# A change to a kernel

A Trainium2 kernel in raw Bass. Each change is traced through the code before it is run; then its result is given, and at the end why.

## The inputs

From the reference program:

~~~python
D_MODEL = 1024
BATCH = 1
SEQ = 512
DEPTH = 2
EPS = 1e-6
GRID_W = 64
D_MIX = D_MODEL
HEAD_DIM = 64
ATT_HEADS = (D_MIX // 2) // HEAD_DIM
ATT_KV_HEADS = 2
ATT_GROUP = ATT_HEADS // ATT_KV_HEADS
ATT_WIDTH = ATT_HEADS * HEAD_DIM
KV_WIDTH = ATT_KV_HEADS * HEAD_DIM
ATT_SCALE = HEAD_DIM ** -0.5
Q_BLOCK = 128
ROPE_THETA = 10000.0
ROPE_AXIS_DIM = HEAD_DIM // 2
HGRN_WIDTH = D_MIX // 4
HGRN_DK = 64
HGRN_DV = 64
HGRN_HEADS = HGRN_WIDTH // HGRN_DV
HGRN_CHUNK = 16
CONV_WIDTH = D_MIX - ATT_WIDTH - HGRN_WIDTH
CONV_KERNEL = 31
CONV_PAD = (CONV_KERNEL - 1) // 2
D_FF = 4 * D_MODEL
IN_COLS = ATT_WIDTH + 2 * KV_WIDTH + 5 * HGRN_WIDTH + 2 * CONV_WIDTH
ROT_DIM = HEAD_DIM // 4
ROPE_THETA_2 = 500000.0
NORM_EPS = 1e-6
NEG_INF = -1e30
NSA_HEADS = 8
NSA_GROUPS = 2
NSA_HPG = NSA_HEADS // NSA_GROUPS
CMP_LEN = 32
CMP_STRIDE = 16
CMP_HIDDEN = 256
SLC_LEN = 64
SLC_TOPN = 8
WINDOW = 256
SB_HEADS = 8
GLA_HEADS = 4
GLA_DK = 64
GLA_DV = 128
GLA_RANK = 16
GLA_TAU = 16.0
def setup_inputs(seed=0):
    out = dict(first_inputs(seed))
    for name, value in second_inputs(seed + 1).items():
        if name != "x":
            out[name + "_2"] = value
    return out
def setup_inputs(seed=0):
    import zlib
    import numpy as np
    out = dict(_drawn_inputs(seed))
    spreads = {}
    factors = {'q_norm': 8.0,
     'k_norm': 8.0,
     'conv_b': 3.014,
     'conv_ln_b': 5.975,
     'norm_mix_2': 4.705,
     'b_gate_2': 8.0,
     'nsa_cmp_pos_k_2': 8.0,
     'nsa_cmp_pos_v_2': 17.612,
     'nsa_cmp_wk1_2': 3.882,
     'nsa_cmp_wk2_2': 3.671,
     'gla_b_alpha_2': 4.363,
     'gla_norm_2': 8.0,
     'fox_b_f_2': 46.613,
     'norm_ff_2': 3.64,
     'norm_final_2': 7.995}
    for name, (base, spread) in spreads.items():
        noise = np.random.default_rng([zlib.crc32(name.encode()), seed]).standard_normal(out[name].shape)
        drawn = base * np.exp(spread * noise) if base else spread * noise
        out[name] = jnp.asarray(drawn.astype(out[name].dtype))
    for name, factor in factors.items():
        out[name] = (out[name] * factor).astype(out[name].dtype)
    return out
~~~

## The kernel

This version passes the check below. Parts that the changes do not touch are left out, as marked.

~~~python
from contextlib import ExitStack
import numpy as np
import concourse.bass as bass
from concourse import mybir
F32 = mybir.dt.float32
F32R = mybir.dt.float32r
BF16 = mybir.dt.bfloat16
I32 = mybir.dt.int32
U8 = mybir.dt.uint8
ALU = mybir.AluOpType
ACT = mybir.ActivationFunctionType
AX_X = mybir.AxisListType.X
P = 128
T = 512
NT = T // P
D = 1024
NK = D // P
DEPTH = 2
HD = 64
EPS = 1e-6
UNIT = 1024
WB = 3
FF = 4 * D
# ... lines 24 to 27 left out
FB = FF // D
# ... lines 29 to 46 left out
for _name, _n in (("norm_mix", 8), ("norm_ff", 8), ("b_gate", 32), ("pe_k", 16), ("pe_v", 16), ("b_alpha", 2),
                  ("gla_norm", 1), ("fox_b", 1), ("final", 8)):
# ... lines 49 to 55 stand in the diff
GROUPS2 = [("nsa_in", [(8, 1)] * 11), ("stick_in", [(8, 1)] * 12), ("mix0", MIX),
           ("gla_in", [(8, 1)] * 12), ("mix1", MIX), ("fox_in", [(8, 1)] * 12), ("mix2", MIX),
# ... lines 58 to 74 stand in the diff
    x_in, consts_in, masks_in, rope_in, cmpmask_in, freq_in = (
        given[n] for n in ("x", "consts", "masks", "rope", "cmpmask", "freq"))
    vec1_in, vec2_in, w1_in, w2_in, pos_in, cmpw_in, cmpw2_in, alpha_in = (
        given[n] for n in ("vec1", "vec2", "stream1", "stream2", "positions", "cmpw", "cmpw2", "alpha"))
    ctx = ExitStack()
    with ctx:
        used = {}
        def sb(name, shape, dt=F32, scope=ctx):
            used[name] = used.get(name, 0) + 1
            name = f"{name}_{used[name]}"
            tile = scope.enter_context(nc.sbuf_tensor(name, shape, dt))
            rest = (-(int(np.prod(shape[1:])) * BYTES[dt]) // 32 * 32) % ALIGN
            if rest:
                scope.enter_context(nc.sbuf_tensor(f"{name}_pad", [P, rest], U8))
            return tile
        sems = []
        def sem(name):
            s = ctx.enter_context(nc.semaphore(name))
# ... lines 93 to 100 stand in the diff
        w_lo = sb("w_lo", [P, WB, UNIT], F32R)
        C = sb("C", [P, len(CONSTS), P])
        ident, ones, pair_ones, rot1, rot2, neg_tri, neg_ones = (C[:, i, :] for i in range(7))
# ... lines 104 to 113 left out
        pair = sb("pair", [P, 2, T])
        yt = sb("yt", [P, 2, T])
# ... lines 116 to 119 left out
        B = [banks[:, i, :] for i in range(6)]
        dve_chain, act_chain = sem("dve_chain"), sem("act_chain")
        consts_loaded, masks_loaded, rope_loaded, pos_loaded = (sem("consts_loaded"), sem("masks_loaded"),
                                                                sem("rope_loaded"), sem("pos_loaded"))
        x_loaded = [sem(f"x_loaded{i}") for i in range(2)]
# ... lines 125 to 130 stand in the diff
        out_split, conv_split = sem("out_split"), sem("conv_split")
        x_scaled, h_split, mid_ready = sem("x_scaled"), sem("h_split"), sem("mid_ready")
        attention_sems = [[sem(f"{n}_{i}") for n in ("s_ready", "max_ready", "exp_done", "p_normed", "pt_turned", "pt_ready",
                                                     "pv_done", "o_free")] for i in range(2)]
        v_turned, v_ready, p_scaled = sem("v_turned"), sem("v_ready"), sem("p_scaled")
        softplus_ready, rate_ready, key_ready, decay_summed = (sem("softplus_ready"), sem("rate_ready"), sem("key_ready"),
                                                               sem("decay_summed"))
        gap_ready, decay_ready, terms_ready, level_scored, level_kept = (
            sem("gap_ready"), sem("decay_ready"), sem("terms_ready"), sem("level_scored"), sem("level_kept"))
# ... lines 140 to 156 left out
        def up(s, n=1):
            total[s.num] = total.get(s.num, 0) + n
            return s
        def since(s):
            return begin.get(s.num, 0)
        def new_layer():
            begin.update(total)
        pe, act, dve, pool, sp = nc.tensor, nc.scalar, nc.vector, nc.gpsimd, nc.sync
# ... lines 165 to 167 left out
        def split_hi(u):
# ... lines 169 to 180 stand in the diff
        def wait_lo(eng, u):
            mine = by_dve(u)
            eng.wait_ge(lo_split_dve if mine else lo_split, sum(by_dve(x) == mine for x in range(u + 1)))
        def split_lo_dve(u):
# ... lines 185 to 216 stand in the diff
                self.operands = operands or (lambda nk: (hH, hL))
                self.tiles = [(u, t, x[5] + t) for u, x in enumerate(UNITS) if (x[0], x[2]) == (layer, group)
                              for t in range(x[4])]
                self.first = self.tiles[0][2]
                self.k = 0
            def some(self, tile, ks, ready, opens, closes):
                u, t, n = self.tiles[tile]
                _, _, _, nk, ntile, _ = UNITS[u]
# ... lines 225 to 229 left out
                for j, k in enumerate(ks):
                    ready(k)
                    c = k * ntile * P + t * P
                    wh, wl = w_hi[:, u % WB, c:c + P], w_lo[:, u % WB, c:c + P]
# ... lines 234 to 238 left out
            def products(self, count=None, ready=None, sums=None):
                for _ in range(len(self.tiles) if count is None else min(count, len(self.tiles))):
                    self.part(NK, ready, sums)
                    ready = sums = None
            def part(self, count, ready=None, sums=None):
                if self.tiles:
                    u, t, n = self.tiles[0]
                    _, _, _, nk, ntile, _ = UNITS[u]
                    H, Lo = self.operands(nk)
                    if self.k == 0:
                        wait_lo(pe, u)
                        if n >= 2:
                            pe.wait_ge(acc_free[n % 2], n // 2)
                    for k in range(self.k, min(nk, self.k + count)):
                        if ready:
                            ready(k)
                        c = k * ntile * P + t * P
                        wh, wl = w_hi[:, u % WB, c:c + P], w_lo[:, u % WB, c:c + P]
                        pe.matmul(acc[n % 2][:, :], wh, H[:, k, :], start=(k == 0), stop=False)
                        pe.matmul(acc[n % 2][:, :], wl, H[:, k, :], start=False, stop=False)
                        last = pe.matmul(acc[n % 2][:, :], wh, Lo[:, k, :], start=False, stop=(k == nk - 1))
                        if sums:
                            sums(k)
                    self.k = k + 1
                    if self.k == nk:
                        last.then_inc(acc_ready[n % 2], 1)
                        self.tiles.pop(0)
                        self.k = 0
            def evacuate(self, take, count=None):
                for _ in range(len(self.tiles) if count is None else min(count, len(self.tiles))):
                    u, _, n = self.tiles.pop(0)
                    dve.wait_ge(acc_ready[n % 2], n // 2 + 1)
                    take(n - self.first, acc[n % 2], acc_free[n % 2], n // 2 + 1)
                    if u + 2 < len(UNITS) and by_dve(u + 2):
                        split_lo_dve(u + 2)
            def split_ahead(self, count=None):
                for _ in range(len(self.tiles) if count is None else min(count, len(self.tiles))):
                    u, t, _ = self.tiles.pop(0)
                    if t == UNITS[u][4] - 1:
                        split_hi(u + WB)
# ... lines 279 to 309 left out
        def sum_squares(r, sq):
            if r:
                pe.wait_ge(rstd_ready, r)
            pe.wait_ge(sq_added, (NK - 1) * (r + 1))
            pe.matmul(B[0][:, :], ones, sq[:, 0, :], start=True, stop=True).then_inc(sq_summed, 1)
        def out_pe(layer, early, late, ready, out_tiles=None):
# ... lines 316 to 322 left out
        def out_act(layer, gains, y, sq):
            ahead = Group(layer, "out")
            first = ahead.first
# ... lines 326 to 332 left out
        def add_and_scale(r, tiles, y, hi, lo, sq, scaled=True):
            for k in range(NK + 1):
                if k < NK:
                    tiles.evacuate(add_to_x, 1)
                if k:
                    if scaled:
                        scale_dve(r, y, hi, lo, k - 1)
                    if scaled or k < NK:
                        add_square(r, sq, k - 1)
        def out_dve(layer, y, hi, lo, sq):
            add_and_scale(2 * layer + 1, Group(layer, "out"), y, hi, lo, sq)
        def h_ready(r):
            return lambda k: pe.wait_ge(h_split, NK * r + k + 1)
# ... lines 346 to 375 stand in the diff
            def added(k):
                n = first + k
                ahead.split_ahead(1)
                act.wait_ge(acc_free[n % 2], n // 2 + 1)
            if last:
# ... lines 381 to 388 stand in the diff
                dve.wait_ge(free, value)
# ... lines 390 to 404 stand in the diff
                (self.s_ready, self.max_ready, self.exp_done, self.p_normed, self.pt_turned, self.pt_ready, self.pv_done,
# ... lines 406 to 611 left out
        def turn_pe(tiles, base, turn_banks=TURN_BANKS):
# ... lines 613 to 625 left out
        class Recurrence:
# ... lines 627 to 673 left out
            def dve(self, run, q, ks, both, other=None, take=None, side=None):
                dve.tensor_scalar(self.refs[:, run, 0:self.dirs, 0:NT - 1], self.BB[run][:, :, P:T:P], -1.0, None, ALU.mult)\
                    .then_inc(up(refs_ready), 1)
                for s in range(self.n + 2):
# ... lines 678 to 687 left out
                    if 1 <= s <= self.n:
                        d, h = self.steps[s - 1]
                        if h:
# ... lines 691 to 693 left out
                            KK, QQ = (self.QK[:, (s - 1) % 2, i, :] for i in range(2))
# ... lines 695 to 759 left out
            def pe(self, run, q, both, other=None, side=None):
                for s in range(self.n):
# ... lines 762 to 774 left out
                    QQ, KK = (self.QK[:, s % 2, 1, :], self.QK[:, s % 2, 0, :]) if h else (q, both)
# ... lines 776 to 872 left out
        def angles_dve(k):
            turn = 2 * np.pi
            parts = [6.28125]
# ... lines 876 to 908 left out
        def next_gains(layer):
            if layer == LAYERS - 1:
                return None
            at = V1["norm_mix"] if layer + 1 < DEPTH else V2["norm_mix"]
            return vecs[(layer + 1) % 2][:, at:at + NK]
        def first_layer(layer):
            vec = vecs[layer % 2]
            new_layer()
            scope = ExitStack()
            with scope:
# ... lines 919 to 929 stand in the diff
                terms = sb("terms", [P, 6, T], F32, scope)
                phases = {}
                with ExitStack() as s1:
                    phases["att"] = dict(P=sb("probs", [P, 3, 2, T], F32, s1), PT=sb("probsT", [P, 2, NT, T], F32, s1),
# ... lines 934 to 947 left out
                att = PairAttention(attention_sems[0], passes, A["P"], A["PT"], A["stat"], None, 0, take_output=split_pair,
                                    p_scaled=p_scaled)
# ... lines 950 to 955 left out
                def on_tensor():
# ... lines 957 to 1030 left out
                            last.then_inc(up(conv_var), 1)
# ... lines 1032 to 1038 stand in the diff
                        r, d = i // 2, i % 2
                        f, t = Z[:, forget_at[d] + r, :], 3 * (i % 2)
                        n = FIRST_TILE[layer, "first_in"] + 4 + i
# ... lines 1042 to 1116 left out
                    att.act(side=conv_act)
                    for j in range(2):
                        act.wait_ge(conv_pre, since(conv_pre) + j + 1)
                        act.activation(conv_s[:, j, :], conv_c[:, j, :], ACT.Sigmoid).then_inc(up(conv_gate), 1)
# ... lines 1121 to 1127 stand in the diff
                                                SCALE, None, ALU.mult))
                    dve.wait_ge(rstd_ready, 2 * layer + 1)
                    def to_Z(first):
                        def take(i, a, free, value):
                            dve.tensor_tensor(Z[:, first + i, :], a[:, :], rstd[:, :], ALU.mult).then_inc(up(free), 1)
# ... lines 1133 to 1211 left out
                    def conv_dve(slot):
# ... lines 1213 to 1231 left out
                        if slot == CONV_NORM + 4:
                            dve.wait_ge(conv_rstd, since(conv_rstd) + 1)
                            for j in range(2):
                                g, b = V1["ln_g"] + j, V1["ln_b"] + j
                                link(dve, dve.tensor_tensor(conv_c[:, j, :], conv_c[:, j, :], tmp[:, :], ALU.mult))
                                dve.tensor_scalar(conv_c[:, j, :], conv_c[:, j, :], vec[:, g:g + 1], vec[:, b:b + 1],
                                                  ALU.mult, ALU.add).then_inc(up(conv_pre), 1)
                    att.dve(side=conv_dve)
                    for j in range(2):
                        dve.wait_ge(conv_gate, since(conv_gate) + 3 + j)
                        link(dve, dve.tensor_tensor(conv_c[:, j, :], conv_c[:, j, :], conv_s[:, j, :], ALU.mult))
                        link(dve, dve.tensor_copy(hH[:, 6 + j, :], conv_c[:, j, :]))
                        dve.tensor_tensor(hL[:, 6 + j, :], conv_c[:, j, :], hH[:, 6 + j, :], ALU.subtract)\
# ... lines 1245 to 1251 stand in the diff
                on_scalar()
                on_vector()
        stacked, cmp_loaded, blocks_ready, hidden_ready, hidden_gelu, cmp_made, cmp_taken, cmp_turned = (
            sem(n) for n in ("stacked", "cmp_loaded", "blocks_ready", "hidden_ready", "hidden_gelu", "cmp_made",
                             "cmp_taken", "cmp_turned"))
        mask_loaded = sem("mask_loaded")
        cmp_scored, cmp_shifted, cmp_exped, cmp_normed, cmp_flat, cmp_kept = (
            sem(n) for n in ("cmp_scored", "cmp_shifted", "cmp_exped", "cmp_normed", "cmp_flat", "cmp_kept"))
# ... lines 1260 to 1264 left out
        out_scaled, out_turned, out_copied, out_squared, out_rstd, out_normed, out_normed_act = (
            sem(n) for n in ("out_scaled", "out_turned", "out_copied", "out_squared", "out_rstd", "out_normed",
                             "out_normed_act"))
        gate_opened_nsa, y_split = sem("gate_opened_nsa"), sem("y_split")
        def second_layer(layer):
            vec = vecs[layer % 2]
            new_layer()
            scope = ExitStack()
            with scope:
# ... lines 1274 to 1279 stand in the diff
                small = sb("small", [P, T], F32, scope)
# ... lines 1281 to 1286 stand in the diff
                    sig = sb("sig", [P, 4, T], F32, s1)
                with ExitStack() as s1:
                    stack = sb("stack", [P, 4, T], F32, s1)
                    blocks_sb = sb("cblocks", [P, 16, 62], F32, s1)
# ... lines 1291 to 1304 left out
                with ExitStack() as s1:
                    part = sb("sp_part_sb", [P, 2, 1280], F32, s1)
# ... lines 1307 to 1321 left out
                for t in range(4):
                    nsa.append([
                        dict(kind="causal", q=Z0[:, t, :], k=Z0[:, 6, :], gate=3 * t + 1,
                             v=lambda kt, a: turned0[7][:, kt, HD * a:HD * a + HD],
                             first=(cv[:, t % 2, :], probs_c[:, t // 2, :])),
# ... lines 1327 to 1421 left out
                def on_tensor():
# ... lines 1423 to 1579 left out
                    gated.products()
                    pe.wait_ge(v_ready, since(v_ready) + 14)
                    fox.pe(Group(layer, "gate3"))
# ... lines 1583 to 1589 stand in the diff
                def on_scalar():
                    rstd_act(2 * layer)
                    for kv in range(2):
                        act.dma_start(cw1[kv].rearrange("p j c -> p (j c)"),
                                      cmpw_in[layer - DEPTH, kv]).then_inc(up(cmp_loaded, 16), 16)
                        act.dma_start(cw2[kv].rearrange("p m c -> p (m c)"),
                                      cmpw2_in[layer - DEPTH, kv]).then_inc(up(cmp_loaded, 16), 16)
                    nsa_in = Group(layer, "nsa_in")
                    first = nsa_in.first
# ... lines 1599 to 1612 left out
                    def mix(branch, amid, behind):
                        ahead = Group(layer, f"mix{branch}")
# ... lines 1615 to 1715 left out
                    first = gate3.first
                    fox.act(gate3)
                    ahead = Group(layer, "mix3")
                    for n in range(NK):
                        col = V2["b_gate"] + 3 * NK + n
                        act.wait_ge(acc_free[(first + n) % 2], (first + n) // 2 + 1)
                        act.activation(Z0[:, n, :], Z0[:, n, :], ACT.Sigmoid, bias=vec[:, col:col + 1])\
                            .then_inc(up(gate_opened), 1)
# ... lines 1724 to 1730 stand in the diff
                    def take_to(tile, scaled=0):
                        def take(i, a, free, value):
                            if i < scaled:
                                ins = dve.scalar_tensor_tensor(tile(i), a[:, :], SCALE, rstd[:, :], ALU.mult, ALU.mult)
                            else:
                                ins = dve.tensor_tensor(tile(i), a[:, :], rstd[:, :], ALU.mult)
                            ins.then_inc(up(free), 1)
# ... lines 1738 to 1771 left out
                    for g in range(2):
                        for blk in range(2):
                            at = 256 * blk
# ... lines 1775 to 1808 left out
                        def take(t, a, free, value):
                            i, half = t % 4, t // 8
                            n, f = NK * branch + 4 * half + i, 4 * half + i
                            if t % 8 < 4:
                                if half:
                                    dve.wait_ge(branch_mixed, since(branch_mixed) + NK * branch + 4)
                                dve.tensor_tensor(sig[:, i, :], a[:, :], rstd[:, :], ALU.mult).then_inc(up(free), 1)
                                dve.wait_ge(free, value)
                                dve.drain().then_inc(up(gate_scaled), 1)
                                return
                            dve.wait_ge(gate_opened, since(gate_opened) + n + 1)
                            add_branch(branch, f, sig[:, i, :], a, free, value)
# ... lines 1821 to 1912 left out
                    for i in range(4):
# ... lines 1914 to 1919 left out
                        dve.tensor_tensor(yL[:, i, :], heads[i], yH[:, i, :], ALU.subtract).then_inc(up(y_split), 1)
                    mix(2)
                    fox.dve(Group(layer, "gate3"), take_to(to_Z0))
                    def take_last(i, a, free, value):
                        dve.wait_ge(gate_opened, since(gate_opened) + 3 * NK + i + 1)
                        add_branch(3, i, Z0[:, i, :], a, free, value)
                        dve.wait_ge(branch_mixed, since(branch_mixed) + 3 * NK + i + 1)
                        link(dve, dve.tensor_copy(hH[:, i, :], mixed[:, i, :]))
# ... lines 1928 to 1934 stand in the diff
# ... lines 1935 to 1939 left out
        for layer in range(DEPTH):
            first_layer(layer)
        for layer in range(DEPTH, LAYERS):
# ... lines 1943 to 1951 left out
    for name, half, width, n in (("rot1", 16, 32, HD), ("rot2", 8, 16, 16)):
# ... lines 1953 to 1984 left out
    return a.reshape(a.shape[0], -1, P).transpose(0, 2, 1)
# ... lines 1986 to 1992 stand in the diff
    return w.reshape(w.shape[0], w.shape[1], 2, 4, HD).transpose(0, 1, 3, 2, 4).reshape(w.shape)
def head_rows(w):
    return np.concatenate([head_order(w[:, 0:512].swapaxes(1, 2)).swapaxes(1, 2), w[:, 512:]], axis=1)
def stream1(w_in, w_out, up, down):
# ... lines 1997 to 2002 left out
def stream2(w_in, w_branch, w_out, up, down):
# ... lines 2004 to 2013 left out
    units = cut(np.concatenate([q, rest, small], axis=2)) + cut(sb_w) + mix(0)
    units += cut(np.concatenate([gla, gla_g], axis=2)) + mix(1) + cut(fox) + mix(2) + gate(3) + branch(3) + cut(w_out)
    return np.stack(units + mlp_units(up, down), axis=1)
def kernel(x, w_in, w_out, norm_mix, norm_mlp, q_norm, k_norm, hgrn_lb_fwd, hgrn_lb_bwd, hgrn_norm, conv_w, conv_b,
# ... lines 2018 to 2031 left out
    final = np.broadcast_to(a(norm_final_2)[None], (DEPTH, D))
# ... lines 2033 to 2053 left out
~~~

## The check

Each version is built for the chip and then run in the instruction-level simulator with its race detector on. The run must end, and the outputs must be finite and agree with the reference within bounds. A version can fail by a data race, a semaphore race, a deadlock, NaN or inf, wrong values, a read of memory that it has not written, or a refusal by the build. The simulator fills memory that was never written with NaN and refuses most reads of bytes that still belong to an earlier tile.

## Change 1, to the kernel above

~~~diff
--- before.py
+++ after.py
@@ -49,7 +49,22 @@
     V2[_name] = _at
     _at += _n
 NV2 = _at
-FF_GROUPS = [g for b in range(FB) for g in ((f"up{b}", [(8, 1)] * 8), (f"down{b}", [(8, 1)] * 8))]
+QUADS = 4
+HALVES = 2
+PRODUCTS = ("A11", "A12", "S1", "S4", "S2", "S3", "A22")
+LOW_ORDER = ("A11", "A12", "S1", "S2", "S4", "S3", "A22")
+X_SLOT = dict(A11=0, A12=1, S1=2, S4=3, S2=0, S3=1, A22=2)
+W_QUAD = dict(A11=0, A12=1, S1=0, S4=3, S2=0, S3=2, A22=1)
+W_SUM = dict(S1=0, S3=2, S2=4, A22=6)
+PRODUCT_BANK = dict(A11=0, A12=2, S1=4, S4=4, S2=0, S3=0, A22=0)
+OPENS = ("A11", "A12", "S1")
+PRODUCT_TO = dict(A11=(0, 0), A12=(0, 0), S1=(1, 1), S4=(0, 1), S2=(0, 1), S3=(1, 1), A22=(1, 0))
+TAKEN = ("A11", "S1", "A12", "S4", "S2", "S3", "A22")
+MULS = HALVES * len(PRODUCTS)
+def taken_after(name):
+    return HALVES * (TAKEN.index(name) + 1)
+FF_GROUPS = [g for b in range(FB - 1) for g in ((f"up{b}", [(8, 1)] * 8), (f"mul{b}", [(2, 0)] * MULS))]
+FF_GROUPS += [(f"up{FB - 1}", [(8, 1)] * 8), (f"down{FB - 1}", [(8, 1)] * 8)]
 GROUPS1 = [("first_in", [(8, 1)] * 12), ("late_in", [(8, 1)] * 8), ("out", [(8, 1)] * 8)] + FF_GROUPS
 ROTATED = (0, 1, 2, 3, 6, 8)
 MIX = ([(8, 1)] * 4 + [(4, 2)] * 2) * 2
@@ -58,17 +73,33 @@
            ("gate3", [(8, 1)] * 8), ("mix3", [(4, 2)] * 4), ("out", [(8, 1)] * 8)] + FF_GROUPS
 LAYERS = 2 * DEPTH
 def plan_units():
-    units, first_tile, n = [], {}, 0
+    units, first_tile, first_mul, quads_at, n = [], {}, {}, {}, 0
     for layer in range(LAYERS):
         j = 0
         for group, shapes in GROUPS1 if layer < DEPTH else GROUPS2:
             first_tile[layer, group] = n
+            if group.startswith("mul"):
+                b = int(group[3:])
+                first_mul[layer, b], quads_at[layer, b] = len(units), j
+                units += [(layer, -1, group, nk, ntile, n) for nk, ntile in shapes]
+                j += QUADS * HALVES
+                continue
             for nk, ntile in shapes:
                 units.append((layer, j, group, nk, ntile, n))
                 n += ntile
                 j += 1
-    return units, first_tile
-UNITS, FIRST_TILE = plan_units()
+    return units, first_tile, first_mul, quads_at
+UNITS, FIRST_TILE, FIRST_MUL, QUADS_AT = plan_units()
+def mul_of(u):
+    layer, _, group, _, _, _ = UNITS[u]
+    if not group.startswith("mul"):
+        return None
+    b = int(group[3:])
+    return layer * (FB - 1) + b, u - FIRST_MUL[layer, b]
+RANK = []
+for _u in range(len(UNITS)):
+    RANK.append((RANK[-1] if RANK else -1) + (mul_of(_u) is None))
+BY_RANK = [u for u in range(len(UNITS)) if mul_of(u) is None]
 def ranges(kind, qt):
     return {"full": (0, NT), "causal": (0, qt + 1), "window": (max(0, qt - 2), qt + 1), "fox": (0, qt + 1)}[kind]
 def program(nc, given, out):
@@ -93,8 +124,10 @@
             sems.append(s)
             return s
         xT = sb("xT", [P, NK, T])
-        hH = sb("hH", [P, NK, T], F32R)
-        hL = sb("hL", [P, NK, T], F32R)
+        with ExitStack() as s0:
+            hH = sb("hH", [P, NK, T], F32R, s0)
+            hL = sb("hL", [P, NK, T], F32R, s0)
+        quads = sb("quads", [P, QUADS, HALVES, UNIT])
         rstd = sb("rstd", [P, T])
         w_raw = sb("w_raw", [P, 2, UNIT])
         w_hi = sb("w_hi", [P, WB, UNIT], F32R)
@@ -125,6 +158,11 @@
         vec_loaded, stored, matrices_loaded = sem("vec_loaded"), sem("stored"), sem("matrices_loaded")
         w_loaded = [sem(f"w_loaded{i}") for i in range(2)]
         hi_split, lo_split, lo_split_dve = sem("hi_split"), sem("lo_split"), sem("lo_split_dve")
+        quad_loaded = [sem(f"quad_loaded{i}") for i in range(QUADS)]
+        w_summed, mul_used = sem("w_summed"), sem("mul_used")
+        mid_made, x_summed, x_high, x_low = sem("mid_made"), sem("x_summed"), sem("x_high"), sem("x_low")
+        product_ready, product_taken = sem("product_ready"), sem("product_taken")
+        rows_turned, rows_taken = sem("rows_turned"), sem("rows_taken")
         acc_ready = [sem(f"acc_ready{i}") for i in range(2)]
         acc_free = [sem(f"acc_free{i}") for i in range(2)]
         sq_ready, sq_added, sq_summed, rstd_ready = sem("sq_ready"), sem("sq_added"), sem("sq_summed"), sem("rstd_ready")
@@ -169,12 +207,28 @@
             if u >= len(UNITS):
                 return
             _, _, _, nk, ntile, _ = UNITS[u]
-            w = nk * ntile * P
-            act.wait_ge(w_loaded[u % 2], 16 * (u // 2 + 1))
+            if mul_of(u) is None:
+                w, at = nk * ntile * P, RANK[u]
+                act.wait_ge(w_loaded[at % 2], 16 * (at // 2 + 1))
+                raw = w_raw[:, at % 2, 0:w]
+            else:
+                w, (g, m) = UNIT, mul_of(u)
+                name, half = PRODUCTS[m // HALVES], m % HALVES
+                if name in W_SUM:
+                    act.wait_ge(w_summed, 4 * HALVES * g + W_SUM[name] + half + 1)
+                else:
+                    act.wait_ge(quad_loaded[W_QUAD[name]], 16 * HALVES * (g + 1))
+                raw = quads[:, W_QUAD[name], half, :]
             if u >= WB:
-                n = UNITS[u - WB][5] + UNITS[u - WB][4] - 1
-                act.wait_ge(acc_ready[n % 2], n // 2 + 1)
-            act.activation(w_hi[:, u % WB, 0:w], w_raw[:, u % 2, 0:w], ACT.Copy).then_inc(hi_split, 1)
+                before = mul_of(u - WB)
+                if before is None:
+                    n = UNITS[u - WB][5] + UNITS[u - WB][4] - 1
+                    act.wait_ge(acc_ready[n % 2], n // 2 + 1)
+                elif before[1] % HALVES == 0:
+                    act.wait_ge(mul_used, len(PRODUCTS) * before[0] + before[1] // HALVES + 1)
+                else:
+                    act.wait_ge(product_ready, MULS * before[0] + before[1] + 1)
+            act.activation(w_hi[:, u % WB, 0:w], raw, ACT.Copy).then_inc(hi_split, 1)
         def by_dve(u):
             layer, j, group, _, _, _ = UNITS[u]
             return layer < DEPTH and j >= 2 and group in ("first_in", "late_in")
@@ -185,32 +239,51 @@
             _, _, _, nk, ntile, _ = UNITS[u]
             w = nk * ntile * P
             dve.wait_ge(hi_split, u + 1)
-            dve.tensor_tensor(w_lo[:, u % WB, 0:w], w_raw[:, u % 2, 0:w], w_hi[:, u % WB, 0:w], ALU.subtract)\
+            dve.tensor_tensor(w_lo[:, u % WB, 0:w], w_raw[:, RANK[u] % 2, 0:w], w_hi[:, u % WB, 0:w], ALU.subtract)\
                 .then_inc(lo_split_dve, 1)
         def load_unit(u):
             layer, j, _, nk, ntile, _ = UNITS[u]
-            w = nk * ntile * P
-            if u >= 2:
-                wait_lo(sp, u - 2)
-            sp.dma_start(w_raw[:, u % 2, 0:w], (w1_in if layer < DEPTH else w2_in)[layer % DEPTH, j, :, 0:w])\
-                .then_inc(w_loaded[u % 2], 16)
+            w, at = nk * ntile * P, RANK[u]
+            if at >= 2:
+                wait_lo(sp, BY_RANK[at - 2])
+            sp.dma_start(w_raw[:, at % 2, 0:w], (w1_in if layer < DEPTH else w2_in)[layer % DEPTH, j, :, 0:w])\
+                .then_inc(w_loaded[at % 2], 16)
+        def load_quad(layer, b, i):
+            if i == 0:
+                if b:
+                    wait_lo(sp, FIRST_MUL[layer, b - 1] + MULS - 1)
+                else:
+                    n = FIRST_TILE[layer, "out"] + NK - 1
+                    sp.wait_ge(acc_ready[n % 2], n // 2 + 1)
+            sp.dma_start(quads[:, i // HALVES, i % HALVES, :],
+                         (w1_in if layer < DEPTH else w2_in)[layer % DEPTH, QUADS_AT[layer, b] + i, :, :])\
+                .then_inc(quad_loaded[i // HALVES], 16)
         def load_vec(layer):
             n = NV1 if layer < DEPTH else NV2
             sp.dma_start(vecs[layer % 2][:, 0:n], (vec1_in if layer < DEPTH else vec2_in)[layer % DEPTH])\
                 .then_inc(vec_loaded, 16)
         def load_weights(layer):
             for u, unit in enumerate(UNITS):
-                if unit[0] == layer and u >= 2:
+                if unit[0] == layer and u >= 2 and mul_of(u) is None:
                     load_unit(u)
+                    for b in range(FB - 1):
+                        if unit[2] == f"up{b}":
+                            at = unit[5] - FIRST_TILE[layer, f"up{b}"]
+                            for i in {3: (0,), 4: (1,), 5: (2,), 6: (3,), 7: (4, 5, 6, 7)}.get(at, ()):
+                                load_quad(layer, b, i)
                 if unit[0:2] == (layer, 12) and layer + 1 < LAYERS:
                     load_vec(layer + 1)
         def split_lo(layer):
             for u, (of, _, _, nk, ntile, _) in enumerate(UNITS):
                 if of != layer or by_dve(u):
                     continue
-                w = nk * ntile * P
+                if mul_of(u) is None:
+                    w, raw = nk * ntile * P, w_raw[:, RANK[u] % 2, 0:nk * ntile * P]
+                else:
+                    m = mul_of(u)[1]
+                    w, raw = UNIT, quads[:, W_QUAD[PRODUCTS[m // HALVES]], m % HALVES, :]
                 pool.wait_ge(hi_split, u + 1)
-                pool.tensor_tensor(w_lo[:, u % WB, 0:w], w_raw[:, u % 2, 0:w], w_hi[:, u % WB, 0:w], ALU.subtract)\
+                pool.tensor_tensor(w_lo[:, u % WB, 0:w], raw, w_hi[:, u % WB, 0:w], ALU.subtract)\
                     .then_inc(lo_split, 1)
         class Group:
             def __init__(self, layer, group, operands=None):
@@ -346,30 +419,97 @@
         def split_dve(hi, lo, src):
             link(dve, dve.tensor_copy(hi, src))
             link(dve, dve.tensor_tensor(lo, src, hi, ALU.subtract))
-        def mlp_pe(layer, H2, L2, midH, midL, sq, behind=None):
+        def product_bank(name, t):
+            return B[PRODUCT_BANK[name] + t]
+        def products_pe(g, layer, b, XH, XL):
+            for i, name in enumerate(PRODUCTS):
+                pe.wait_ge(x_low, len(PRODUCTS) * g + LOW_ORDER.index(name) + 1)
+                for half in range(HALVES):
+                    u = FIRST_MUL[layer, b] + HALVES * i + half
+                    wait_lo(pe, u)
+                    for t in range(2):
+                        if half == 0 and name not in OPENS:
+                            before = [x for x in PRODUCTS[:i] if PRODUCT_BANK[x] == PRODUCT_BANK[name]][-1]
+                            pe.wait_ge(product_taken, MULS * g + taken_after(before) - 1 + t)
+                        elif half == 0 and g:
+                            before = [x for x in PRODUCTS if PRODUCT_BANK[x] == PRODUCT_BANK[name]][-1]
+                            pe.wait_ge(product_taken, MULS * (g - 1) + taken_after(before) - 1 + t)
+                        for kk in range(2):
+                            k, c = 2 * half + kk, slice(t * P, t * P + P)
+                            xh, xl = XH[:, X_SLOT[name], k, c], XL[:, X_SLOT[name], k, c]
+                            wh, wl = w_hi[:, u % WB, kk * T:kk * T + T], w_lo[:, u % WB, kk * T:kk * T + T]
+                            bank, ends = product_bank(name, t)[:, :], half == HALVES - 1 and kk == 1
+                            pe.matmul(bank, xh, wh, start=(name in OPENS and k == 0), stop=False, skip_group_check=True)
+                            pe.matmul(bank, xl, wh, start=False, stop=False, skip_group_check=True)
+                            last = pe.matmul(bank, xh, wl, start=False, stop=ends, skip_group_check=True)
+                        if half == HALVES - 1:
+                            last.then_inc(product_ready, 1)
+                        elif t == 1:
+                            last.then_inc(mul_used, 1)
+        def rows_back_pe(layer, k, rows):
+            if k == 0:
+                pe.wait_ge(product_taken, MULS * (layer + 1) * (FB - 1))
+            if k >= 2:
+                pe.wait_ge(rows_taken, NK * layer + k - 1)
+            for t in range(NT):
+                last = pe.transpose(B[1 + k % 2][:, t * P:(t + 1) * P], rows[:, t, k * P:(k + 1) * P], ident)
+            last.then_inc(rows_turned, 1)
+        def mlp_pe(layer, H2, L2, midH, midL, XH, XL, rows, sq, behind=None):
             r = 2 * layer + 1
             for b in range(FB):
-                Group(layer, f"up{b}", lambda nk: (H2, L2)).products(
-                    ready=h_ready(r) if b == 0 else None,
-                    sums=(lambda k: sum_squares(r, sq) if k == NK - 1 else None) if b == 0 else None)
+                ups = Group(layer, f"up{b}", lambda nk: (H2, L2))
+                if b < FB - 1:
+                    ups.products(ready=h_ready(r) if b == 0 else None,
+                                 sums=(lambda k: sum_squares(r, sq) if k == NK - 1 else None) if b == 0 else None)
+                    products_pe(layer * (FB - 1) + b, layer, b, XH, XL)
+                    continue
+                for k in range(NK):
+                    ups.products(1)
+                    rows_back_pe(layer, k, rows)
                 down = Group(layer, f"down{b}", lambda nk: (midH, midL))
-                ready = lambda k, b=b: pe.wait_ge(mid_ready, since(mid_ready) + NK * b + k + 1)
-                if b < FB - 1 or behind is None:
+                ready = lambda k: pe.wait_ge(mid_ready, since(mid_ready) + k + 1)
+                if behind is None:
                     down.products(ready=ready)
                     continue
                 for k in range(NK):
                     down.products(1, None if k else ready)
                     behind(k)
-        def mlp_act(layer, gains, y, sq, side=None, last=None):
-            for b in range(FB):
-                Group(layer, f"up{b}").split_ahead()
-                ahead = Group(layer, f"down{b}")
-                if b == FB - 1:
-                    break
+        def parts_of(mid, spare):
+            first, second = slice(0, T // 2), slice(T // 2, T)
+            return dict(A11=mid[:, 0:4, first], A12=mid[:, 4:8, first], A21=mid[:, 0:4, second], A22=mid[:, 4:8, second],
+                        S1=mid[:, 0:4, second], S2=mid[:, 0:4, first], S4=mid[:, 4:8, first],
+                        S3=spare[:, :, :].rearrange("p a (h t) -> p (a h) t", h=2))
+        def high_act(g, name, parts, XH):
+            slot = X_SLOT[name]
+            if name in ("A11", "A12", "A22"):
+                act.wait_ge(mid_made, NK * g + (4 if name == "A11" else NK))
+            else:
+                act.wait_ge(x_summed, 4 * g + ("S3", "S1", "S2", "S4").index(name) + 1)
+            before = [x for x in PRODUCTS[:PRODUCTS.index(name)] if X_SLOT[x] == slot]
+            if before:
+                act.wait_ge(product_ready, MULS * g + HALVES * (PRODUCTS.index(before[-1]) + 1))
+            elif g:
+                before = [x for x in PRODUCTS if X_SLOT[x] == slot]
+                act.wait_ge(product_ready, MULS * (g - 1) + HALVES * (PRODUCTS.index(before[-1]) + 1))
+            act.activation(XH[:, slot, :, :], parts[name], ACT.Copy).then_inc(x_high, 1)
+        HIGH_AT = {0: "A12", 1: "S1", 2: "S2", 3: "S4", 5: "S3", 7: "A22"}
+        def mlp_act(layer, gains, y, sq, XH, mid, spare, side=None, last=None):
+            parts = parts_of(mid, spare)
+            for b in range(FB - 1):
+                g = layer * (FB - 1) + b
+                ups = Group(layer, f"up{b}")
                 for k in range(NK):
-                    ahead.split_ahead(1)
+                    ups.split_ahead(1)
+                    if k == 4:
+                        high_act(g, "A11", parts, XH)
                     if side and b == 1:
                         side(k)
+                for m in range(MULS):
+                    if m in HIGH_AT:
+                        high_act(g, HIGH_AT[m], parts, XH)
+                    split_hi(FIRST_MUL[layer, b] + m + WB)
+            Group(layer, f"up{FB - 1}").split_ahead()
+            ahead = Group(layer, f"down{FB - 1}")
             first = ahead.first
             if gains is not None:
                 act.wait_ge(vec_loaded, 16 * (layer + 2))
@@ -381,8 +521,83 @@
                 last(added)
             else:
                 scale_act(2 * layer + 2, gains, y, sq, added)
-        def mlp_dve(layer, midH, midL, r_sb, y, sq, side=None):
+        def mlp_dve(layer, midH, midL, XH, XL, mid, rows, r_sb, y, sq, side=None):
+            parts = parts_of(mid, r_sb)
+            dve.memset(rows[:, :, :], 0.0)
             dve.wait_ge(rstd_ready, 2 * layer + 2)
+            def part(i, a, free, value):
+                z = mid[:, i, :]
+                dve.scalar_tensor_tensor(z, a[:, :], 0.0, rstd[:, :], ALU.max, ALU.mult).then_inc(up(free), 1)
+                dve.wait_ge(free, value)
+                dve.tensor_tensor(z, z, z, ALU.mult).then_inc(mid_made, 1)
+            def x_sum(g, name, first, second, op):
+                n = 4 * g + ("S3", "S1", "S2", "S4").index(name)
+                dve.wait_ge(mid_made, NK * g + (4 if name == "S3" else NK))
+                if n:
+                    dve.wait_ge(x_summed, n)
+                dve.tensor_tensor(parts[name], parts[first], parts[second], op).then_inc(x_summed, 1)
+            def low(g, name):
+                n = len(PRODUCTS) * g + LOW_ORDER.index(name)
+                dve.wait_ge(x_high, n + 1)
+                dve.tensor_tensor(XL[:, X_SLOT[name], :, :], parts[name], XH[:, X_SLOT[name], :, :], ALU.subtract)\
+                    .then_inc(x_low, 1)
+            def w_sum(g, b, name, half):
+                n = 4 * HALVES * g + W_SUM[name] + half
+                first, second, into, unread = dict(S1=(2, 0, 0, "A11"), S3=(3, 2, 2, None), S2=(3, 0, 0, "S1"),
+                                                   A22=(1, 0, 1, "A12"))[name]
+                if unread:
+                    wait_lo(dve, FIRST_MUL[layer, b] + HALVES * PRODUCTS.index(unread) + half)
+                for q in (first, second):
+                    dve.wait_ge(quad_loaded[q], 16 * HALVES * (g + 1))
+                if n:
+                    dve.wait_ge(w_summed, n)
+                dve.tensor_tensor(quads[:, into, half, :], quads[:, first, half, :], quads[:, second, half, :], ALU.subtract)\
+                    .then_inc(w_summed, 1)
+            def take(g, name):
+                half, n = PRODUCT_TO[name]
+                for t in range(2):
+                    at = MULS * g + taken_after(name) - 2 + t
+                    dve.wait_ge(product_ready, MULS * g + HALVES * PRODUCTS.index(name) + t + 1)
+                    if at:
+                        dve.wait_ge(product_taken, at)
+                    into = rows[:, 2 * half + t, n * T:n * T + T]
+                    dve.tensor_tensor(into, product_bank(name, t)[:, :], into, ALU.add).then_inc(product_taken, 1)
+            for b in range(FB - 1):
+                g = layer * (FB - 1) + b
+                ups = Group(layer, f"up{b}")
+                for k in range(NK):
+                    if k == NK - 1:
+                        w_sum(g, b, "S1", 0)
+                    ups.evacuate(part, 1)
+                    if k == 3:
+                        x_sum(g, "S3", "A11", "A21", ALU.subtract)
+                    if k == 5:
+                        low(g, "A11")
+                    if side and b == 1:
+                        side(k)
+                x_sum(g, "S1", "A21", "A22", ALU.add)
+                low(g, "A12")
+                w_sum(g, b, "S1", 1)
+                x_sum(g, "S2", "S1", "A11", ALU.subtract)
+                low(g, "S1")
+                x_sum(g, "S4", "A12", "S2", ALU.subtract)
+                take(g, "A11")
+                low(g, "S2")
+                low(g, "S4")
+                w_sum(g, b, "S2", 0)
+                w_sum(g, b, "S2", 1)
+                take(g, "S1")
+                take(g, "A12")
+                low(g, "S3")
+                w_sum(g, b, "S3", 0)
+                w_sum(g, b, "S3", 1)
+                low(g, "A22")
+                take(g, "S4")
+                w_sum(g, b, "A22", 0)
+                w_sum(g, b, "A22", 1)
+                take(g, "S2")
+                take(g, "S3")
+                take(g, "A22")
             def hidden(i, a, free, value):
                 r = r_sb[:, i % 2, :]
                 dve.scalar_tensor_tensor(r, a[:, :], 0.0, rstd[:, :], ALU.max, ALU.mult).then_inc(up(free), 1)
@@ -390,15 +605,13 @@
                 link(dve, dve.tensor_tensor(r, r, r, ALU.mult))
                 link(dve, dve.tensor_copy(midH[:, i, :], r))
                 dve.tensor_tensor(midL[:, i, :], r, midH[:, i, :], ALU.subtract).then_inc(up(mid_ready), 1)
-            for b in range(FB):
-                Group(layer, f"up{b}").evacuate(hidden)
-                down = Group(layer, f"down{b}")
-                if b == FB - 1:
-                    break
-                for k in range(NK):
-                    down.evacuate(add_to_x, 1)
-                    if side and b == 1:
-                        side(k)
+            ups = Group(layer, f"up{FB - 1}")
+            for k in range(NK):
+                ups.evacuate(hidden, 1)
+                dve.wait_ge(rows_turned, NK * layer + k + 1)
+                dve.tensor_tensor(xT[:, k, :], B[1 + k % 2][:, :], xT[:, k, :], ALU.add).then_inc(rows_taken, 1)
+            down = Group(layer, f"down{FB - 1}")
+            dve.wait_ge(rows_taken, NK * (layer + 1))
             add_and_scale(2 * layer + 2, down, y, hH, hL, sq, layer < LAYERS - 1)
         class PairAttention:
             def __init__(self, sems_of, passes, P_sb, PT_sb, stat, gate, fill, extra=None, take_output=None, p_scaled=None):
@@ -919,11 +1132,16 @@
                 conv_u = sb("conv_u", [P, 2, T + 30], F32, scope)
                 conv_c = sb("conv_c", [P, 2, T], F32, scope)
                 with ExitStack() as mlp_scope:
-                    midH = sb("midH", [P, NK, T], F32R, mlp_scope)
-                    midL = sb("midL", [P, NK, T], F32R, mlp_scope)
+                    with ExitStack() as s1:
+                        midH = sb("midH", [P, NK, T], F32R, s1)
+                        midL = sb("midL", [P, NK, T], F32R, s1)
+                    XH = sb("XH", [P, 4, 4, T // 2], F32R, mlp_scope)
+                    XL = sb("XL", [P, 4, 4, T // 2], F32R, mlp_scope)
                     H2 = sb("H2", [P, NK, T], F32R, mlp_scope)
                     L2 = sb("L2", [P, NK, T], F32R, mlp_scope)
                     pair_r = sb("relu_sb", [P, 2, T], F32, mlp_scope)
+                    hidden_rows = sb("hidden", [P, NK, T], F32, mlp_scope)
+                    rows = sb("rows", [P, NT, D], F32, mlp_scope)
                 Z = sb("Z", [P, 20, T], F32, scope)
                 cum = sb("cum", [P, 2, 2, T + 1], F32, scope)
                 both_keys = sb("both_keys", [P, 2, T], F32, scope)
@@ -1032,7 +1250,7 @@
                     att.pe(side=conv_pe)
                     out_tiles.some(1, [0, 1, 2], out_ready, False, False)
                     out_pe(layer, None, [3, 6, 7], out_ready, out_tiles)
-                    mlp_pe(layer, H2, L2, midH, midL, pair)
+                    mlp_pe(layer, H2, L2, midH, midL, XH, XL, rows, pair)
                 def on_scalar():
                     rstd_act(2 * layer)
                     def rates_act(i):
@@ -1121,7 +1339,7 @@
                     act.preload_act_table_set(LOG_EXP)
                     next_bounds_act()
                     out_act(layer, vec[:, V1["norm_mlp"]:V1["norm_mlp"] + NK], yt, pair)
-                    mlp_act(layer, next_gains(layer), yt, pair, None if layer else angles_act)
+                    mlp_act(layer, next_gains(layer), yt, pair, XH, hidden_rows, pair_r, None if layer else angles_act)
                 def on_vector():
                     dve.wait_ge(vec_loaded, 16 * (layer + 1))
                     link(dve, dve.tensor_scalar(vec[:, V1["q_norm"]:V1["q_norm"] + 1], vec[:, V1["q_norm"]:V1["q_norm"] + 1],
@@ -1245,7 +1463,7 @@
                             .then_inc(up(conv_split), 1)
                     next_bounds_dve(vec)
                     out_dve(layer, yt, H2, L2, pair)
-                    mlp_dve(layer, midH, midL, pair_r, yt, pair, None if layer else angles_dve)
+                    mlp_dve(layer, midH, midL, XH, XL, hidden_rows, rows, pair_r, yt, pair, None if layer else angles_dve)
                 on_sync()
                 on_gpsimd()
                 on_tensor()
@@ -1274,6 +1492,9 @@
                 with ExitStack() as s1:
                     midH = sb("midH2", [P, NK, T], F32R, s1)
                     midL = sb("midL2", [P, NK, T], F32R, s1)
+                with ExitStack() as s1:
+                    XH = sb("XH2", [P, 4, 4, T // 2], F32R, s1)
+                    XL = sb("XL2", [P, 4, 4, T // 2], F32R, s1)
                 mixed = sb("mixed", [P, NK, T], F32, scope)
                 yH = sb("yH", [P, 4, T], F32R, scope)
                 yL = sb("yL", [P, 4, T], F32R, scope)
@@ -1281,6 +1502,8 @@
                 with ExitStack() as s1:
                     H2, L2 = sb("H2_2", [P, NK, T], F32R, s1), sb("L2_2", [P, NK, T], F32R, s1)
                     pair_r = sb("relu2", [P, 2, T], F32, s1)
+                    hidden_rows = sb("hidden2", [P, NK, T], F32, s1)
+                    rows = sb("rows2", [P, NT, D], F32, s1)
                 Z0 = sb("Z0", [P, 12, T], F32, scope)
                 Z1 = sb("Z1", [P, 12, T], F32, scope)
                 with ExitStack() as s1:
@@ -1583,7 +1806,7 @@
                     Group(layer, "mix3", operands).products(
                         ready=lambda k: pe.wait_ge(fox.o_free, since(fox.o_free) + k + 1))
                     out_pe(layer, [0, 1, 2, 3], [4, 5, 6, 7], lambda k: pe.wait_ge(out_split, since(out_split) + k + 1))
-                    mlp_pe(layer, H2, L2, midH, midL, pair,
+                    mlp_pe(layer, H2, L2, midH, midL, XH, XL, rows, pair,
                            (lambda k: turn_out_pe(k - 1) if 0 < k < NK - 1 else None) if final else None)
                     if final:
                         end_pe()
@@ -1724,7 +1947,7 @@
                     for n in range(NK):
                         ahead.split_ahead(1)
                     out_act(layer, vec[:, V2["norm_ff"]:V2["norm_ff"] + NK], yt, pair)
-                    mlp_act(layer, next_gains(layer), yt, pair, last=last_act if final else None)
+                    mlp_act(layer, next_gains(layer), yt, pair, XH, hidden_rows, pair_r, last=last_act if final else None)
                 def on_vector():
                     dve.wait_ge(vec_loaded, 16 * (layer + 1))
                     dve.wait_ge(rstd_ready, 2 * layer + 1)
@@ -1928,7 +2151,7 @@
                         dve.tensor_tensor(hL[:, i, :], mixed[:, i, :], hH[:, i, :], ALU.subtract).then_inc(up(out_split), 1)
                     Group(layer, "mix3").evacuate(take_last)
                     out_dve(layer, yt, H2, L2, pair)
-                    mlp_dve(layer, midH, midL, pair_r, yt, pair)
+                    mlp_dve(layer, midH, midL, XH, XL, hidden_rows, rows, pair_r, yt, pair)
                     if final:
                         end_dve()
                 on_sync()
@@ -1986,7 +2209,15 @@
 def tiles(w, nk, cols):
     return w.reshape(w.shape[0], nk, P, cols).transpose(0, 2, 1, 3).reshape(w.shape[0], P, nk * cols)
 def mlp_units(up, down):
-    return [u for b in range(FB) for u in cut(up[:, :, b * D:(b + 1) * D]) + cut(down[:, b * D:(b + 1) * D])]
+    units = []
+    for b in range(FB):
+        rows = down[:, b * D:(b + 1) * D]
+        units += cut(up[:, :, b * D:(b + 1) * D]) + (quarters(rows) if b < FB - 1 else cut(rows))
+    return units
+def quarters(w):
+    half = D // 2
+    return [tiles(w[:, k * half + i * half // 2:k * half + (i + 1) * half // 2, n * half:n * half + half], 2, half)
+            for k, n in ((0, 0), (1, 0), (0, 1), (1, 1)) for i in range(HALVES)]
 def cut(w):
     return [tiles(w[:, :, j:j + P], NK, P) for j in range(0, w.shape[2], P)]
 def head_order(w):
~~~

### Trace

1. Inventory, in diff order.
   - Constants: seven Winograd products, their X slots, W quads, `W_SUM` numbers, banks and orders. `FF_GROUPS` swaps down0 to down2 for `mul` groups of 14 units with `ntile` 0.
   - `plan_units`, `mul_of`, `RANK`, `BY_RANK`: unit numbering, and the `w_raw` slot by rank.
   - `hH`/`hL` get a closed scope, and `quads` lies over them. New semaphores follow.
   - `split_hi`, `split_lo`, `split_lo_dve`, `load_unit`, `load_quad`, `load_weights`: sources and slot waits.
   - `products_pe`, `rows_back_pe`, `mlp_pe`: banks B[0] to B[5].
   - `high_act`, `mlp_act`, `mlp_dve`: XH, XL, `mid`, `rows`, `quads`.
   - Both layers: new tiles and arguments. Host: `quarters` packs the quads.

2. Algebra. Host quads: 0=(k0,n0), 1=(k1,n0), 2=(k0,n1), 3=(k1,n1). `w_sum` gives S1: q2-q0; S2: q3-q0, that is B22-T1; S3: q3-q2; A22: q1-q0, that is B21-T2. Bank 0 holds P1, then adds P6, P7 and -P4. Takes: C11=P1+P2; C12=P5+P3+P1+P6; C22=P5+(P1+P6+P7); C21=P1+P6+P7-P4. `PRODUCT_TO` agrees with all four, so the numbers would be right.

3. Does `quads` over `hH`/`hL` collide? 4·2·1024·4 = 32768 bytes per partition, equal to the two 16384-byte tiles. `load_quad` with i=0, b=0 waits `acc_ready` of the last `out` tile, and PE matmuls complete in order, so the operand reads are over. Later b waits for the low split of the previous group's last unit.

4. Raw slots. `load_unit` waits `wait_lo(sp, BY_RANK[at - 2])`, and `split_hi` waits `16 * (at // 2 + 1)`. The first two up0 units after `out` have consecutive ranks, and a mul unit repeats its predecessor's rank without ever using `w_raw`. The numbering is consistent.

5. Weight slots. The unit after a mul half 0 waits `mul_used` 7g+i+1, which PE raises at half 0, t=1, after both t. The unit `WB` = 3 after a half 1 waits `product_ready` 14g+2i+2, matching two increments per product. Each is reachable once the product itself runs.

6. Start of group g=0, three engines together.
   - ACT, k=4: `split_hi(up7)`, then high A11, which waits `mid_made` 4. k=5, 6, 7 split mul0, mul1, mul2. mul0 needs quad 0, loaded at up positions 3 and 4. mul2 needs quad 1, loaded at 5 and 6.
   - DVE: S3 x-sum at k=3 (`x_summed` 1); low A11 at k=5 waits `x_high` 1, given at ACT k=4. At k=7, `w_sum(S1,0)` waits the low of mul0, then `quad_loaded` 2 and 0.
   - PE: up7 needs `acc_free` from up5, already evacuated. No cycle closes here.

7. X sums. S1 goes over A21 after S3 has read it. S2 goes over A11 after low A11, which waited for ACT's copy. S4 goes over A12 after low A12. `high_act` order A11, A12, S1, S2, S4, S3, A22 equals `LOW_ORDER`, so the `x_high` counts fit.

8. `w_summed` by hand, g=0. The only increments are in `w_sum` itself, on DVE. The wait is `if n: dve.wait_ge(w_summed, n)` with `n = 4 * HALVES * g + W_SUM[name] + half` and `W_SUM = dict(S1=0, S3=2, S2=4, A22=6)`.
   - `w_sum(S1,0)`: n=0, no wait, value becomes 1.
   - `w_sum(S1,1)`: n=1, passes, value becomes 2.
   - The next calls in DVE order are `low(g, "S1")`, x-sum S4, `take(g, "A11")`, low S2, low S4, then `w_sum(g, b, "S2", 0)`.
   - `w_sum(S2,0)`: n=0+4+0=4. The semaphore stands at 2.

9. Could anything bring it from 2 to 4? The two missing increments are those of `w_sum(g, b, "S3", 0)` and `("S3", 1)`. They stand later in the same DVE stream, after `take(g, "S1")`, `take(g, "A12")` and `low(g, "S3")`. Neither ACT, Pool, PE nor a DMA increments `w_summed`. DVE therefore waits on its own later instructions, and its queue is in order.

10. Does DVE get as far as that point? low S1 needs `x_high` 3: ACT m=0 splits mul3 after `mul_used` 1 (PE A11 has x_low 1 and the low of mul0), then m=1 copies S1. `take(A11)` needs `product_ready` 1 and 2, given by PE product A11. low S2 needs ACT m=2 high S2: `x_summed` 3 and `product_ready` 2 hold. low S4 needs m=3: before it `split_hi(mul5)` wants `w_summed` 2, present, and `mul_used` 2 from A12, whose x_low 2 is given. The `unread` wait of S2 half 0 is the low of mul4, whose high split needs `w_summed` 1 and `product_ready` 2. All are met, so DVE reaches the wait for 4.

11. Consequence elsewhere: ACT at m=5 asks `split_hi(mul8)`, name S2, for `w_summed` 0+4+0+1=5, never given. PE stalls before product S2, whose weights never split. Every engine stops in layer 0, b=0.

12. Remaining places, briefly. `rows_back_pe` waits `product_taken` 14·3·(layer+1), then uses B[1] and B[2]; never reached. The `product_taken` thresholds follow `TAKEN`, and the DVE takes run A11, S1, A12, S4, S2, S3, A22, the same order, so that counter has no such mismatch. `angles_dve` and `angles_act` now run beside up1; their buffers are left out and the hang comes earlier. Full space totals cannot be formed from the printed lines. The PSUM read with an SBUF second operand in `take` has only one PSUM input, which the Trainium skill's PSUM page allows.

13. Weighing. The `W_SUM` numbering puts S3 before S2, while DVE issues S2 before S3. The wait for 4 against a value of 2 is independent of timing and comes in the first mul group, ahead of any later wrong value or overlay. A build refusal over space or an unseen conflict in the side work remains only possible. The forecast is a deadlock.

Verdict before the run: it deadlocks (chance of passing: 2 in 100).

### Result

The version deadlocked.

~~~text
DeadlockException: Deadlock detected!
simulate(): machine quiescent with 53 timeline(s) still parked — deadlock:
  core 0 I-2241: parked on SemWait { wait: SyncWait { sync_type: semaphore, id: 127, ant_name: Some("product_taken"), wait_mode: sem_ge_imm, wait_value: Some(3), wait_reg: None }, receive_overhead_ns: 29 }
  core 0 I-2260: parked on De
~~~

## Trying a fix

Step 8 found this: DVE waits for `w_summed` 4 at value 2, ahead of `take(g, "S1")`. The printed `product_taken` 3 is PE's wait before product S4; the remaining text is cut. The numbering must follow DVE's calls: S2 takes 2, S3 takes 4.

~~~diff
--- before.py
+++ after.py
@@ -56,5 +56,5 @@
 X_SLOT = dict(A11=0, A12=1, S1=2, S4=3, S2=0, S3=1, A22=2)
 W_QUAD = dict(A11=0, A12=1, S1=0, S4=3, S2=0, S3=2, A22=1)
-W_SUM = dict(S1=0, S3=2, S2=4, A22=6)
+W_SUM = dict(S1=0, S2=2, S3=4, A22=6)
 PRODUCT_BANK = dict(A11=0, A12=2, S1=4, S4=4, S2=0, S3=0, A22=0)
 OPENS = ("A11", "A12", "S1")
~~~

`w_sum` and `split_hi` read the same dictionary, so DVE now waits for 2 where two increments exist, and ACT asks 3 and 4 for S2, then 5 and 6 for S3. The other printed counters follow their issue orders. The risk lies in faults hidden until now: the `memset` of `rows`, the overlays, and side work whose lines are left out. Passing is more likely than not. Chance of passing: 77 in 100.

The patched version passed the check.

The pass confirms the cause: with the S2 and S3 ordinals exchanged the run ends, and no second fault showed. The patched version was not run on a chip. The patch cures the fault: each wait still covers the preceding sum, no ordering is removed and no part of the change is given up. The doubts about the `memset` of `rows`, the overlays and the side work, the last resting on left-out lines, did not come true in this check.

## Why change 1 failed

An engine with an in-order queue cannot wait for increments that only its own later instructions make. In the code only `w_sum`, on DVE, increments `w_summed`; the Trainium skill's TensorE page calls VectorE's queue strict FIFO, so a chip would hang as well (not run). Before the change no DVE sum fed the down weights: they arrived by DMA in `w_raw` and needed no such count.

The trace in hindsight. Steps 8 and 9 decided it, and their counts and conclusion hold. Step 11 is false in "PE stalls before product S2, whose weights never split": PE stops one product earlier, at S4 half 0, t=0, waiting for `product_taken` 3 while it is 2. The same step's "Every engine stops in layer 0, b=0" is false for SP: by the printed `load_weights` it still loads the first two units of up1 and stops before the third, whose `wait_lo` needs the low split of the first. Step 5 is false in "The unit after a mul half 0 waits": the wait on `mul_used` is made by the unit `WB` = 3 later, which reuses its slot. Its counts 7g+i+1 and 14g+2i+2 are right. Step 8's list of the next DVE calls leaves out `x_sum(g, "S2", "S1", "A11", ALU.subtract)`, which stands directly after `w_sum(g, b, "S1", 1)`; it increments `x_summed`, not `w_summed`, so the count of 2 holds. The patched version, which changes only `W_SUM`, settles within this check the doubts left open in step 12 about space and about `angles_dve` beside up1, both of which rested on left-out lines.

To carry over. When a semaphore counts steps of one engine and each step waits for its own ordinal, compare the ordinal table with the order of the calls on that engine.
